# A change to a kernel

A Trainium2 kernel in Tile. Each change is traced through the code before it is run; then its result is given, and at the end why.

## The inputs

From the reference program:

~~~python
D_MODEL = 1024
BATCH = 1
SEQ = 2048
DEPTH = 1
DEC_BATCH = 1
DEC_SEQ = 64
PAST_LEN = 512
CHUNK = 64
D_A = D_MODEL
D_B = D_MODEL
D_MIX = D_A + D_B
CONV_A_W = 3
CONV_B_W = 4
SSM_HEADDIM = 64
SSM_HEADS = D_B // SSM_HEADDIM
SSM_GROUPS = 4
D_STATE = 128
D_XBC = D_B + 2 * SSM_GROUPS * D_STATE
SPLITS = [D_A, D_A, D_A, D_A, D_B, D_XBC, SSM_HEADS]
D_IN_PROJ = sum(SPLITS)
EPS = 1e-5
kernel_name = "hybrid_shortconv_ssd_stream_step"
_first_inputs = setup_inputs
_narrow_inputs = setup_inputs
~~~

The reference program's inputs, by name, type and shape:

~~~text
x_prompt: float32 [1, 2048, 1024]
x_sample: float32 [1, 64, 1024]
state_conv_a: float32 [1, 1, 2, 1024]
state_conv_b: float32 [1, 1, 3, 2048]
state_ssm: float32 [1, 1, 16, 64, 128]
c_prompt: float32 [1, 1024]
c_sample: float32 [1, 1024]
w_mod: float32 [1, 1024, 3072]
b_mod: float32 [1, 3072]
norm_in_w: float32 [1, 1024]
w_in: float32 [1, 1024, 7184]
conv_a_w: float32 [1, 3, 1024]
norm_a_w: float32 [1, 1024]
conv_b_w: float32 [1, 4, 2048]
conv_b_b: float32 [1, 2048]
dt_bias: float32 [1, 16]
a_log: float32 [1, 16]
d_skip: float32 [1, 16]
norm_b_w: float32 [1, 1024]
w_out: float32 [1, 2048, 1024]
norm_f_w: float32 [1024]
~~~

## The kernel

This version passes the check below. Parts that the changes do not touch are left out, as marked.

~~~python
from collections import deque
from contextlib import ExitStack
import concourse.bass as bass
import concourse.tile as tile
from concourse import mybir
from concourse._compat import with_exitstack
F32 = mybir.dt.float32
F32R = mybir.dt.float32r
AF = mybir.ActivationFunctionType
ALU = mybir.AluOpType
D = 1024
NP_TOK = 2048
NS_TOK = 64
# ... lines 14 to 29 left out
):
    nc = tc.nc
    PE, ACT, DVE, POOL, SP = nc.tensor, nc.scalar, nc.vector, nc.gpsimd, nc.sync
# ... lines 33 to 37 left out
    def pool(stack, name, bufs=1, **kw):
        return stack.enter_context(tc.tile_pool(name=name, bufs=bufs, **kw))
# ... lines 40 to 45 left out
    vb_d = dram.tile([128, 8, NS_TOK], F32, tag="vb_d", name="vb_d")
# ... lines 47 to 85 left out
    def phase_project():
# ... lines 87 to 106 left out
        def after(fn, tags=(), wait=1):
# ... lines 108 to 277 left out
        def z_pair(t0):
# ... lines 279 to 281 left out
            def done(p, f):
                t, n, r = t0 + f, 2 * PASS[p][1], kind["rows"][f]
# ... lines 284 to 290 left out
            return COL_Z + t0 * 128, kind
        def x_pair(t0):
            kind = {"base": 3, "gap": 3}
            def begin(p):
                kind["rows"] = []
                for f in range(2):
                    r, t = row(2 + f, [128, 1094], "raw_row"), t0 + f
# ... lines 298 to 303 left out
            def done(p, f):
                t, r = t0 + f, kind["rows"][f]
# ... lines 306 to 338 left out
            return COL_X + t0 * 128, kind
        def a_pairs(t0):
# ... lines 341 to 343 left out
            def h_begin(p):
                kh["rows"] = []
                for f in range(2):
                    u, t = row(6 + f, [128, 1094], "u_row"), t0 + f
# ... lines 348 to 353 left out
            def h_done(p, f):
                u, c, t = kh["rows"][f], held["c"][f], t0 + f
# ... lines 356 to 391 left out
            def dst(f):
                def at(c0, c1, m):
                    return va_d[c0:c1, :, t0 + f, 0:m].rearrange("c p t -> p c t")
# ... lines 395 to 401 left out
            def b_last(f):
                c = held["c"][f]
                def part(ps, o, n, sample):
                    for col, m0, m in segs(o, n, 0, 2):
                        if (col >= 1024) == sample:
                            if sample:
                                DVE.tensor_tensor(out=mix["va"][:, t0 + f, :], in0=ps[:, m0:m0 + m], in1=c[:, col:col + m], op=ALU.mult)
# ... lines 409 to 419 left out
            return [(col + t0 * 128, k) for col, k in ((COL_C, kc), (COL_H, kh), (COL_G, kg), (COL_B, kb))]
# ... lines 421 to 552 left out
        def sample_parts():
# ... lines 554 to 619 left out
            def join(hf):
# ... lines 621 to 633 left out
                SP.dma_start(out=vb_d[:, 4 * hf:4 * hf + 4, :], in_=zt)
# ... lines 635 to 711 left out
        for gi in range(4):
            t0 = 19 * 7 + 1 + 8 * gi
            hook_at(t0, lambda gi=gi: group_load(gi))
            for i in range(2):
                hook_at(t0 + 3 + i, lambda gi=gi, i=i: x_sums(xin[gi], xin[gi, "ss"], i, i + 1))
            hook_at(t0 + 5, lambda gi=gi: x_scale(xin[gi], xin[gi, "ss"]))
            for j in range(2):
                hook_at(t0 + 6 + 2 * j, lambda gi=gi, j=j: group_turn(gi, j))
# ... lines 720 to 734 left out
        for i, (t0, wait) in enumerate(((23 * 7 + 6, 3), (24 * 7 + 6, 5))):
            hook_at(t0, lambda i=i: sums_in(i))
            for n in range(4):
                behind_at(t0 + wait + n, lambda i=i, n=n: sums_step(i, n))
# ... lines 739 to 768 left out
        for hf, at in ((0, 48 * 7), (1, 49 * 7 + 5)):
# ... lines 770 to 776 left out
        SP.dma_start(out=cst, in_=consts)
# ... lines 778 to 997 left out
        raw_o, fast, xbs = {}, {}, {}
# ... lines 999 to 1010 left out
        def early_o(k):
            raw_o[k] = row(2 + k, [128, D], "wo_raw")
            SP.dma_start(out=raw_o[k], in_=w_out[k * 128:(k + 1) * 128, :])
        def last_pair():
# ... lines 1015 to 1031 left out
            def load_o(k):
                raw_o[k] = (top if homes[k] == "row4" else lp).tile([128, D], F32, tag=homes[k], name="wo_raw")
                SP.dma_start(out=raw_o[k], in_=w_out[k * 128:(k + 1) * 128, :])
# ... lines 1035 to 1043 left out
            for k in range(11):
                split_wo(k, raw_o.pop(k))
# ... lines 1046 to 1060 left out
            mix["raw_o"] = raw_o
# ... lines 1062 to 1102 left out
    loads, held, vb_of = {}, {}, {}
    def split_wo(k, raw):
        hi, lo = wo[k]
        nw = na_w(k) if k < 8 else nb_w(k - 8)
        ACT.activation(out=hi, in_=raw, func=AF.Copy, scale=nw)
        DVE.scalar_tensor_tensor(out=lo, in0=raw, scalar=nw, in1=hi.bitcast(F32), op0=ALU.mult, op1=ALU.subtract)
# ... lines 1109 to 1113 left out
        SP.dma_start(out=xb, in_=xb_d[c, :, hf])
        rb = p.tile([128, 8, 128], F32, tag="row4", name="rb")
        SP.dma_start(out=rb, in_=r_d[c * 16 + hf * 8:c * 16 + hf * 8 + 8, :].partition_broadcast(128))
        loads[c, hf] = [xb, rb]
    def prefetch_z(c, hf):
        zt = mix["sp"].tile([128, 4, 128], F32, tag="zt", name="zt", bufs=2)
        SP.dma_start(out=zt, in_=z_d[c, :, hf * 4:hf * 4 + 4, :])
# ... lines 1121 to 1127 left out
        held[c, hf] = lt
    def phase_mix():
        stack = ExitStack()
        psum = pool(stack, "ps2", bufs=5, space=bass.MemoryType.PSUM, reuse_waits="tile")
        sp = mix["sp"] = pool(stack, "sp", bufs=1, reuse_waits="tile")
# ... lines 1133 to 1135 left out
        def prefetch_va(c):
            va = sp.tile([128, 8, 128], F32, tag="va", name="va")
            SP.dma_start(out=va, in_=va_d[c])
            return va
        def prefetch_x(c):
            xr = sp.tile([128, D], F32, tag="xr", name="xr", bufs=2)
            SP.dma_start(out=xr[:ntok(c)], in_=x_prompt[c * 128:c * 128 + 128, :] if c < 16 else x_sample)
            return xr
        def grow(c, hf):
            if not c:
                return None
            et = sp.tile([128, 4, 128], F32, tag="et", name="et")
# ... lines 1148 to 1152 left out
        def ssd1(c, hf):
# ... lines 1154 to 1163 left out
            bc = sp.tile([128, 4, 128], F32, tag="bc", name="bc")
            xd = sp.tile([128, 8, 64], F32, tag="xd", name="xd")
            xe = sp.tile([128, 8, 64], F32, tag="xe", name="xe")
# ... lines 1167 to 1194 left out
        def join1(c, hf):
            xb = loads[c, hf][0]
            et, py4, po4, ps = held[c, hf]
            yt = sp.tile([128, 4, 128], F32, tag="yt", name="yt", bufs=2)
# ... lines 1199 to 1205 left out
        def join2(c, hf):
# ... lines 1207 to 1209 left out
            if hf == 0:
                vb_of[c] = sp.tile([128, 8, 128], F32, tag="vb", name="vb")
# ... lines 1212 to 1219 left out
        def store_state():
            for hf in range(2):
                ot = sp.tile([128, 4, 128], F32, tag="yt", name="ssm_out", bufs=2)
# ... lines 1223 to 1227 left out
        def split_act(v, n, tag):
            hl = sp.tile([128, 2, 8, 128], F32R, tag=tag, name=tag)
            ACT.copy(out=hl[:, 0, :, 0:n], in_=v[:, :, 0:n])
            return hl
        def split_dve(v, n, hl):
            DVE.tensor_tensor(out=hl[:, 1, :, 0:n], in0=v[:, :, 0:n], in1=hl[:, 0, :, 0:n].bitcast(F32), op=ALU.subtract)
# ... lines 1234 to 1236 left out
            sq = stats.tile([128, 128], F32, tag="sq" + tag, name="sq" + tag, bufs=1)
            DVE.tensor_reduce(out=sq[:, 0:n], in_=v[:, :, 0:n].rearrange("p s t -> p t s"),
                              axis=mybir.AxisListType.X, op=ALU.add)
            return sq
        def inv_rms(sq, n, tag):
            pr = bank("sd")
            PE.matmul(pr[:n, 0:1], sq[:, 0:n], ones[:, 0:1], start=True, stop=True)
            r = stats.tile([128, 1], F32, tag=tag, name=tag, bufs=2)
            rsqrt_mean(pr[:n, 0:1], n, r[:n])
            return r
        def out_hi(hl, k0, c, nn):
            n = ntok(c)
            ps = bank("mm")
            for k in range(8):
                for i in range(2):
                    PE.matmul(ps[:n], hl[:, 0, k, 0:n], wo[k0 + k][i][:, nn * 512:(nn + 1) * 512],
                              start=(k == 0 and i == 0), stop=False)
            return ps
        def out_lo(hl, k0, c, nn, ps):
            n = ntok(c)
            for k in range(8):
                PE.matmul(ps[:n], hl[:, 1, k, 0:n], wo[k0 + k][0][:, nn * 512:(nn + 1) * 512],
                          start=False, stop=(k == 7))
            return ps
        def out_mm(hl, k0, c, nn):
            return out_lo(hl, k0, c, nn, out_hi(hl, k0, c, nn))
        def take_a(c, ps, r):
            n = ntok(c)
            t = sp.tile([128, 512], F32, tag="t", name="t", bufs=2)
            ACT.activation(out=t[:n], in_=ps[:n], func=AF.Copy, scale=r[:n])
            return t
        def take_b(c, nn, t, ps, r, xr, ss):
            n, s = ntok(c), slice(nn * 512, (nn + 1) * 512)
            DVE.scalar_tensor_tensor(out=t[:n], in0=ps[:n], scalar=r[:n], in1=t[:n], op0=ALU.mult, op1=ALU.add)
            DVE.tensor_tensor(out=t[:n], in0=t[:n], in1=gate[:n, s], op=ALU.mult)
            DVE.tensor_tensor(out=xr[:n, s], in0=xr[:n, s], in1=t[:n], op=ALU.add)
            ACT.activation(out=t[:n], in_=xr[:n, s], func=AF.Square, accum_out=ss[:n, nn:nn + 1])
        def last_out(c, hl, t0, t1, r, xr):
            ss = stats.tile([128, 4], F32, tag="fl", name="fl", bufs=1)
            t2 = sp.tile([128, 4, 64], F32, tag="et", name="t2").rearrange("p a b -> p (a b)")
            groups = ((0, 512, t0), (512, 256, t1[:, 0:256]), (768, 256, t1[:, 256:512]))
            for i, (o, w, t) in enumerate(groups):
                s = slice(o, o + w)
                ps = bank("mm")
                for part in range(2):
                    for k in range(8):
                        for a in range(2 - part):
                            PE.matmul(ps[:, 0:w], hl[:, part, k, :], wo[8 + k][a][:, s],
                                      start=(part == 0 and k == 0 and a == 0), stop=(part == 1 and k == 7))
                DVE.scalar_tensor_tensor(out=t, in0=ps[:, 0:w], scalar=r, in1=t, op0=ALU.mult, op1=ALU.add)
                DVE.tensor_tensor(out=t, in0=t, in1=gate[:, s], op=ALU.mult)
                DVE.tensor_tensor(out=xr[:, s], in0=xr[:, s], in1=t, op=ALU.add)
                ACT.activation(out=t, in_=xr[:, s], func=AF.Square, accum_out=ss[:, i:i + 1])
                if i < 2:
                    DVE.tensor_tensor(out=xr[:, s], in0=xr[:, s], in1=nf[:, s], op=ALU.mult)
                else:
                    DVE.tensor_tensor(out=t2, in0=xr[:, s], in1=nf[:, s], op=ALU.mult)
                if i:
                    DVE.tensor_tensor(out=ss[:, 0:1], in0=ss[:, 0:1], in1=ss[:, i:i + 1], op=ALU.add)
            rf = stats.tile([128, 1], F32, tag="rf", name="rf")
            rsqrt_mean(ss[:, 0:1], 128, rf)
            y = y_prompt[c * 128:c * 128 + 128, :]
            DVE.tensor_scalar(out=xr[:, 0:512], in0=xr[:, 0:512], scalar1=rf, scalar2=None, op0=ALU.mult)
            SP.dma_start(out=y[:, 0:512], in_=xr[:, 0:512])
            for o, src in ((768, t2), (512, xr[:, 512:768])):
                ACT.activation(out=xr[:, o:o + 256], in_=src, func=AF.Copy, scale=rf)
            SP.dma_start(out=y[:, 512:1024], in_=xr[:, 512:1024])
        def end_rms(c, ss):
            n = ntok(c)
            DVE.tensor_tensor(out=ss[:n, 0:1], in0=ss[:n, 0:1], in1=ss[:n, 1:2], op=ALU.add)
            rf = stats.tile([128, 1], F32, tag="rf", name="rf")
            rsqrt_mean(ss[:n, 0:1], n, rf[:n])
            return rf
        def scale_out(c, xr, rf):
            n = ntok(c)
            DVE.scalar_tensor_tensor(out=xr[:n], in0=xr[:n], scalar=rf[:n], in1=nf[:n], op0=ALU.mult, op1=ALU.mult)
            SP.dma_start(out=y_prompt[c * 128:c * 128 + 128, :] if c < 16 else y_sample, in_=xr[:n])
        state = mix["state"]
        n, va = NS_TOK, mix["va"]
        raw_o = mix["raw_o"]
        def load_o(k, tag, bufs):
            raw_o[k] = sp.tile([128, D], F32, tag=tag, name="wo_raw", bufs=bufs)
            SP.dma_start(out=raw_o[k], in_=w_out[k * 128:(k + 1) * 128, :])
        for k, tag, bufs in ((12, "xr", 2), (13, "xr", 2), (14, "gate", 1)):
            load_o(k, tag, bufs)
        vb = sp.tile([128, 8, 128], F32, tag="vb", name="vb_s")
        SP.dma_start(out=vb[:, :, 0:n], in_=vb_d)
        for hf in range(2):
            prefetch_z(0, hf)
        load_o(15, "nf", 1)
        vah = split_act(va, n, "vah")
        split_dve(va, n, vah)
        ssd1(0, 0)
# ... lines 1330 to 1349 stand in the diff
        vah = split_act(va, 128, "vah")
        join1(0, 1)
        join2(0, 1)
        prefetch_z(1, 0)
        split_dve(va, 128, vah)
        square(va, 128)
        decay(1, 0)
        sqa = sum_sq(va, 128, "vah")
        xr = prefetch_x(16)
        gate = sp.tile([128, D], F32, tag="gate", name="gate")
        nf = sp.tile([128, D], F32, tag="nf", name="nf")
        SP.dma_start(out=gate, in_=g_d[1].partition_broadcast(128))
        SP.dma_start(out=nf, in_=norm_f_w.partition_broadcast(128))
        ss = stats.tile([128, 2], F32, tag="fs", name="fs", bufs=2)
        pb = out_mm(vbh, 8, 16, 0)
        take_b(16, 0, t0, pb, rbs, xr, ss)
        pb = out_mm(vbh, 8, 16, 1)
        pt = bank("sd")
        PE.transpose(pt[:, 0:128], stash, ident)
        tail = sp.tile([128, 128], F32, tag="yt", name="tail", bufs=2)
        ACT.copy(out=tail, in_=pt[:, 0:128])
        SP.dma_start(out=tile_rows(conv_b_p[0, 0]), in_=tail[0:48, :])
        SP.dma_start(out=tile_rows(conv_b_s[0, 0]), in_=tail[48:96, :])
        SP.dma_start(out=tile_rows(conv_a_p[0, 0]), in_=tail[96:112, :])
        SP.dma_start(out=tile_rows(conv_a_s[0, 0]), in_=tail[112:128, :])
        def ends(c, t, ps, r, xr, ss):
            rf = []
            return (lambda: take_b(c, 1, t, ps, r, xr, ss), lambda: rf.append(end_rms(c, ss)),
                    lambda: scale_out(c, xr, rf[0]))
        pending = ends(16, t1, pb, rbs, xr, ss)
        xr = prefetch_x(0)
        for c in range(16):
            n, nxt, nx2 = 128, c + 1, c + 2
            more = nxt < 16
            vb = vb_of.pop(c)
            vbh = split_act(vb, n, "vbh")
            if more:
                prefetch(nxt, 1)
                prefetch_z(nxt, 1)
            if pending:
                pending[0]()
            if more:
                va = prefetch_va(nxt)
                ssd1(nxt, 0)
            ra = inv_rms(sqa, n, "ra")
            if pending:
                pending[1]()
            split_dve(vb, n, vbh)
            square(vb, n)
            if pending:
                pending[2]()
            sqb = sum_sq(vb, n, "vbh")
            if c == 0:
                SP.dma_start(out=gate, in_=g_d[0].partition_broadcast(128))
            if more:
                xr_next = prefetch_x(nxt)
            if not more:
                store_state()
            pa = out_mm(vah, 0, c, 0)
            if more:
                ssd2(nxt, 0)
                decay(nxt, 1)
            t0 = take_a(c, pa, ra)
            if more:
                join1(nxt, 0)
                ssd1(nxt, 1)
                join2(nxt, 0)
                if nx2 < 16:
                    prefetch(nx2, 0)
                    prefetch_z(nx2, 0)
            pa = out_mm(vah, 0, c, 1)
            rb_ = inv_rms(sqb, n, "rb")
            if more:
                ssd2(nxt, 1)
            t1 = take_a(c, pa, ra)
            if more:
                vah = split_act(va, n, "vah")
                split_dve(va, n, vah)
                square(va, n)
                join1(nxt, 1)
# ... lines 1430 to 1433 left out
            if not more:
                last_out(c, vbh, t0, t1, rb_, xr)
                break
            ss = stats.tile([128, 2], F32, tag="fs", name="fs", bufs=2)
            pb0 = out_mm(vbh, 8, c, 0)
            take_b(c, 0, t0, pb0, rb_, xr, ss)
            pb1 = out_mm(vbh, 8, c, 1)
# ... lines 1441 to 1469 left out
~~~

## The check

Each version is built for the chip and then run in the instruction-level simulator with its race detector on. The run must end, and the outputs must be finite and agree with the reference within bounds. A version can fail by a data race, a semaphore race, a deadlock, NaN or inf, wrong values, a read of memory that it has not written, or a refusal by the build. The simulator fills memory that was never written with NaN and refuses most reads of bytes that still belong to an earlier tile. Tile gives a tile its slot at its first write; tiles of one tag take their slots in the order in which the code first writes them, while other ready work may be reordered; a deadlock over slots is found when the kernel is built.

## Change 1, to the kernel above

~~~diff
--- before.py
+++ after.py
@@ -1330,20 +1330,21 @@
         pa = out_mm(vah, 0, 16, 0)
         square(va, n)
         sqa = sum_sq(va, n, "vah")
-        vbh = split_act(vb, n, "vbh")
-        split_dve(vb, n, vbh)
+        split_wo(11, raw_o[11])
         ssd2(0, 0)
         va = prefetch_va(0)
-        for k in (11, 12, 13):
-            split_wo(k, raw_o[k])
         ra = inv_rms(sqa, n, "ra")
-        t0 = take_a(16, pa, ra)
         join1(0, 0)
         ssd1(0, 1)
+        t0 = take_a(16, pa, ra)
         join2(0, 0)
         prefetch(1, 0)
+        for k in (12, 13):
+            split_wo(k, raw_o[k])
+        vbh = split_act(vb, n, "vbh")
         for k in (14, 15):
             split_wo(k, raw_o[k])
+        split_dve(vb, n, vbh)
         pa = out_mm(vah, 0, 16, 1)
         ssd2(0, 1)
         t1 = take_a(16, pa, ra)
~~~

### Trace

1. The diff is one hunk in the sample prologue of `phase_mix`.
   - `split_act(vb, n, "vbh")` and `split_dve(vb, n, vbh)` move from before `ssd2(0, 0)` to after `join2(0, 0)` (tags `vb`, `vbh`).
   - `split_wo(11, raw_o[11])` moves ahead of `ssd2(0, 0)`; 12 and 13 move behind `prefetch(1, 0)` (tag `xr`). 14 and 15 stay in order (`gate`, `nf`), now between the two vb splits.
   - `t0 = take_a(16, pa, ra)` moves behind `join1(0, 0)` and `ssd1(0, 1)` (PSUM `mm`, tag `t`).

2. Names. `vb` is `vb_s`, loaded by `SP.dma_start(out=vb[:, :, 0:n], in_=vb_d)`. `join2` fills `vb_of[c]`, a dictionary entry, and does not rebind the local `vb`. `n` stays 64 across the hunk. `va` is rebound by `prefetch_va(0)` after `square(va, n)` and `sum_sq`, as before. The moved splits therefore read the sample tile, columns 0:64, which that DMA wrote.

3. Consumers of `vbh`. The first printed reader is `pb = out_mm(vbh, 8, 16, 0)`, well below the hunk, so both halves `hl[:, 0]` and `hl[:, 1]` are written before it in code order. It reads only 0:64, which is what the splits write. No unwritten byte is read.

4. Consumers of `wo`. The `out_mm(vah, 0, 16, ...)` calls use `wo[0..7]`; those with `k0 = 8` use `wo[8..15]`. All of 11 to 15 are split before `out_mm(vbh, 8, 16, 0)`. The writing order 11, 12, 13, 14, 15 is unchanged.

5. Raw slots. `raw_o[12]` and `raw_o[13]` hold both `xr` buffers; the next `xr` tile is `prefetch_x(16)`, after the hunk. `gate` and `nf` are next taken there too. `prefetch(1, 0)` takes `row4` for `rb`; `raw_o[11]` may live under that tag, its home being left out, but its reader now comes earlier. These tags keep readers ahead of the next writer.

6. PSUM. Could `pa`, held longer, starve `ssd2` or `ssd1` of a bank? `take_a` needs `pa`, `ra` and a `t` buffer. `ra` comes from `inv_rms` over `sqa`, made before `ssd2(0, 0)`. The `t` tag has two buffers and this is its first printed use, so `t0` and `t1` both fit. Nothing in `take_a` depends on `join1` or `ssd1`, so a bank wait can be met by running it earlier. The tags inside `bank` and the ssd bodies are left out.

7. The `vb` slot. `sp` has `bufs=1`, and `vb_of[c] = sp.tile([128, 8, 128], F32, tag="vb", name="vb")` gives no override: one slot. `vb_s` owns it by its DMA. `join2(0, 0)`, now earlier in the code, makes the first write of the second tile while two readers of `vb_s` are still to come. That write cannot have the slot until `split_act` and `split_dve` are done. Is that a cycle?

8. The edges by hand: first write of `vb_of[0]` → release of `vb_s` → `split_dve` → `split_act` → `vb_s` load and a `vbh` slot. The load waits on `vb_d`, stored by the earlier `join`. No earlier `vbh` tile appears in printed lines. Neither split reads anything made by `join2`, `prefetch(1, 0)` or `split_wo`. The chain does not return to `join2`.

9. A strictly code-ordered DVE queue would nevertheless close a ring, since `split_dve` stands behind `join2` if that write is on DVE. Tile fixes first writes within a tag to code order: `vb_s`, then `vb_of[0]`, which holds. Other ready work may be reordered where the order on its engine is not fixed, and both splits are ready from early on. They can be issued before the blocked write, and the queue then carries them in that order. The release depends on all accessors, so the new tile cannot overwrite unread bytes: no race and no stale read follow either.

10. Operands. No instruction is new. The Trainium skill's ScalarE page allows the scale as a `[128,1]` per-partition operand, which `take_a` and `split_wo` use; only positions change. Table switches caused by a new ACT order would cost time, not values. Tile shapes and the pool's tags are unchanged, so space does not grow.

11. Weighing. The riskiest item is the single `vb` slot, asked for by `join2(0, 0)` ahead of its last two readers in code order. It closes because `vbh = split_act(vb, n, "vbh")` and `split_dve(vb, n, vbh)` depend on nothing behind the blocked write. The remaining risk is a build-time deadlock through edges in the left-out bodies. The forecast is a pass, with moderate confidence.

Verdict before the run: it passes the check (chance of passing: 62 in 100).

### Result

The version deadlocked.

~~~text
DeadlockException: Deadlock detected!
Tile vb_12038 (needed by I-12040, InstTensorTensor from kernel.py::1219) is waiting for a slot of tag 'vb' (without tag= or offset=, a tile's tag is its name) of pool 'sp' (bufs=1); all of that tag's slots are held by vb_s_11932.
Tile zt_12104 (needed by I-12105, InstDMACopy from kernel.py::1120) is waiting for a slot of tag 'zt' (without tag= or offset=, a tile's tag is its name) of pool 'sp' (bufs=2); all of that tag's slots are held by zt_11934, zt_11936.
If the tiles on a line above must be live at the same time, raise bufs= for their tag or give some of them another tag.
  line 1467, in kernel: with _tile.TileContext(nc) as tc:
~~~

## Trying a fix

Steps 7 and 9 name the slot but dismiss the ring. The InstTensorTensor of line 1219, in `join2(0, 0)`, is the first write of vb_12038; tag `vb` has bufs=1 and vb_s_11932 holds the slot. Its remaining readers are `split_act` and `split_dve`, which the change put behind `join2(0, 0)`. Nothing those splits read is missing, so the likely link is the DVE queue: the blocked write stands before `split_dve`, whose completion must release vb_s. The zt lines follow: zt_12104 needs a slot of bufs=2 held by zt_11934 and zt_11936, the two `prefetch_z(0, hf)` tiles, whose readers are likely in the stopped joins. The repair puts both readers of vb_s ahead of that first write. Placing them directly before `join2(0, 0)` keeps the rest of the new order; moving `join2` down would also delay what follows it.

~~~diff
--- before.py
+++ after.py
@@ -1338,12 +1338,12 @@
         ssd1(0, 1)
         t0 = take_a(16, pa, ra)
+        vbh = split_act(vb, n, "vbh")
+        split_dve(vb, n, vbh)
         join2(0, 0)
         prefetch(1, 0)
         for k in (12, 13):
             split_wo(k, raw_o[k])
-        vbh = split_act(vb, n, "vbh")
         for k in (14, 15):
             split_wo(k, raw_o[k])
-        split_dve(vb, n, vbh)
         pa = out_mm(vah, 0, 16, 1)
         ssd2(0, 1)
~~~

Both splits now precede the second `vb` tile in code, and they need only the loaded vb_s and a `vbh` slot, so the slot can be released and the joins can free `zt`. No tile or buffer is added. The failed build reached `join2(0, 0)` with no PSUM wait reported, which speaks for the later `take_a`. The remaining risk is a later slot wait that this one hid, for instance around `xr`, or an edge in a left-out body. Chance of passing: 88 in 100.

The patched version passed the check.

The pass confirms that the ring is gone once both readers of `vb_s` precede `join2(0, 0)`; it does not show that the DVE queue was the link, a guess the try marked likely. The patch cures the fault, which lies in the build; no run on a chip is shown. The readers of the two `zt` tiles are in left-out lines, so that the joins free them is inferred; the patch moves no `zt` code, and that wait went too. It gives up placing `split_act` behind the `wo` splits of 12 and 13, and `split_dve` behind those of 12 to 15. That moving `join2` would "delay what follows it" was not tested.

## Why change 1 failed

Where the order on an engine is fixed, as `tc.manual_schedule()` fixes it here, a tag with one slot needs the readers of its old tile placed ahead of a first write of its next tile on the same engine. The pool's `bufs=1`, with no override on either `vb` tile, gives the count, and the release of a tile depends on all its accessors. Before the change, `split_act` and `split_dve` stood ahead of `ssd2(0, 0)`, so both readers came before the joins.

On a chip. The build stops while the instructions are being ordered, so no program exists and nothing reaches a chip.

The trace in hindsight. Step 7 found the right slot and the right two readers, and step 9 even wrote out the ring. Step 9 then went wrong with "They can be issued before the blocked write, and the queue then carries them in that order." It took it that other ready work may be reordered here too, while `with tc.manual_schedule():`, in the left-out lines, makes every engine issue its instructions in the order written.

Step 8 checked data and slot edges only and left out a possible edge from order on an engine. The printed code shows the written order: `split_dve` issues `DVE.tensor_tensor`, and it follows `join2(0, 0)`, `prefetch(1, 0)` and four `split_wo` calls, each with its own DVE instruction. The patched version keeps `join1(0, 0)`, `ssd1(0, 1)` and `take_a` ahead of the splits and passes, so their later place alone was not the fault.

Step 6 made the same mistake about PSUM with "so a bank wait can be met by running it earlier": in the order written, `take_a` cannot run ahead of what stands before it on its engine. No bank wait was reported, so this did not decide the result.

No step visited `zt`, whose two buffers are filled by `prefetch_z(0, hf)` before `prefetch_z(1, 0)` asks for a third tile. Step 11 named the riskiest item correctly and closed it on the same assumption.

To carry over. When, under `tc.manual_schedule()`, a change moves a last reader of a tile in a one-slot tag behind the code, on the same engine, that first writes the next tile of that tag, expect a build-time deadlock. Where the order on an engine is fixed, its other ready work is not reordered.
